# A change to a kernel

A Trainium2 kernel in raw Bass. Each change is traced through the code before it is run; then its result is given, and at the end why.

## The inputs

From the reference program:

~~~python
D_MODEL = 1024
BATCH = 1
SEQ = 1024
DEPTH = 1
DEC_BATCH = 8
DEC_SEQ = 1
PAST_LEN = 4096
PAGE_SIZE = 128
D_MIX = D_MODEL
NSA_WIDTH = D_MIX // 2
SSM_WIDTH = D_MIX - NSA_WIDTH
HEAD_DIM = 64
N_HEADS = NSA_WIDTH // HEAD_DIM
N_KV = 2
GQA = N_HEADS // N_KV
KV_WIDTH = N_KV * HEAD_DIM
N_BRANCH = 3
CMP_BLOCK = 32
SEL_BLOCK = 64
CMP_PER_SEL = SEL_BLOCK // CMP_BLOCK
N_SEL = 16
WINDOW = 512
WIN_QBLOCK = 128
SEL_QCHUNK = 32
SSM_GROUP = 16
N_SSM_GROUPS = SSM_WIDTH // SSM_GROUP
SSM_STATE = 64
N_BUCKETS = 32
MAX_DISTANCE = 128
N_MEM = 256
MEM_HEADS = 4
MEM_HEAD_DIM = 128
MEM_WIDTH = MEM_HEADS * MEM_HEAD_DIM
D_FF = -(-(8 * D_MODEL) // (3 * 256)) * 256
EPS = 1e-6
NEG = -1e30
TINY = 1e-30
FORCE = 1e4
SCALE = HEAD_DIM ** -0.5
MEM_SCALE = MEM_HEAD_DIM ** -0.5
OFF_KVC = NSA_WIDTH
OFF_KVS = OFF_KVC + 2 * KV_WIDTH
OFF_KVW = OFF_KVS + 2 * KV_WIDTH
OFF_GATE = OFF_KVW + 2 * KV_WIDTH
OFF_U = OFF_GATE + N_HEADS * N_BRANCH
IN_COLS = OFF_U + SSM_WIDTH
~~~

The reference program's inputs, by name, type and shape:

~~~text
x_prompt: float32 [1, 1024, 1024]
x_sample: float32 [8, 1, 1024]
cache_kv_cmp: float32 [1, 320, 128, 2, 2, 64]
cache_kv_sel: float32 [1, 320, 128, 2, 2, 64]
cache_kv_win: float32 [1, 8, 512, 2, 2, 64]
state_ssm_re: float32 [1, 8, 32, 64]
state_ssm_im: float32 [1, 8, 32, 64]
cache_mem_kv: float32 [1, 8, 256, 2, 4, 128]
page_table: int32 [8, 32]
mem_prompt: float32 [1, 256, 1024]
w_in: float32 [1, 1024, 1816]
w_out: float32 [1, 1024, 1024]
norm_g: float32 [1, 6, 1024]
grp_norm_g: float32 [1, 1024]
cmp_pos: float32 [1, 2, 32, 64]
cmp_proj: float32 [1, 2, 64, 64]
rel_bias: float32 [32, 8]
ssm_a_re: float32 [1, 32, 64]
ssm_a_im: float32 [1, 32, 64]
ssm_b_re: float32 [1, 32, 64, 16]
ssm_b_im: float32 [1, 32, 64, 16]
ssm_c_re: float32 [1, 32, 16, 64]
ssm_c_im: float32 [1, 32, 16, 64]
ssm_d: float32 [1, 512]
ssm_log_dt: float32 [1, 32]
glu_w: float32 [1, 512, 512]
glu_b: float32 [1, 512]
mem_norm_g: float32 [1, 1024]
xq: float32 [1, 1024, 512]
xkv: float32 [1, 1024, 1024]
xo: float32 [1, 512, 1024]
ffn_wi: float32 [1, 1024, 5632]
ffn_wo: float32 [1, 2816, 1024]
~~~

## The kernel

This version passes the check below. Parts that the changes do not touch are left out, as marked.

~~~python
from contextlib import ExitStack
from math import log, pi
import numpy as np
import concourse.bass as bass
from concourse import mybir
F32 = mybir.dt.float32
F32R = mybir.dt.float32r
I32 = mybir.dt.int32
U32 = mybir.dt.uint32
ALU = mybir.AluOpType
ACT = mybir.ActivationFunctionType
X = mybir.AxisListType.X
P = 128
# ... lines 14 to 17 left out
DB = 8
TC = T + DB
CH = 3 * P
CL = TC - 2 * CH
HD = 64
NH = 8
# ... lines 24 to 28 left out
CB = 32
# ... lines 30 to 54 left out
SC = HD ** -0.5
NEG = -1e30 / SC
FLOOR = -1e20 / SC
XSC = P ** -0.5
QS = 4
# ... lines 60 to 69 left out
def tile_units(i):
    out = [(i, 0, 0, 0, 4 * (i + 1))]
    for h in range(NH):
        out.append((i, h, 1, 0, P * (i + 1)))
        k0 = max(0, i - 4) * P
        out.append((i, h, 2, k0, P * (i + 1) - k0))
    return out
def attention_units():
    long = [u for i in range(NT - 1, NT // 2 - 1, -1) for u in tile_units(i)]
    short = [u for i in range(NT // 2) for u in tile_units(i)]
    return [unit for pair in zip(long, short) for unit in pair]
def unit_places():
    units = {u[0:3]: a for a, u in enumerate(attention_units())}
    heads = [u[0:2] for u in attention_units() if u[2] == 1]
    compressed = [u[0] for u in attention_units() if u[2] == 0]
    return units, heads, compressed
# ... lines 86 to 93 stand in the diff
        for k in group_tiles(grp):
            items += [("g", k), ("u", k)] if k > 1 else []
        items += [("o", grp, m) for m in range(0, 8, 2)]
    return items
def group_tiles(grp):
# ... lines 99 to 108 stand in the diff
LAG = 3
EARLY = 10
ACT_PAIRS = range(5, NPAIR, 2)
SAMPLE_MEM = {0: ["xR"], NT: ["xS"]}
MEM_SUMS = {2: [0], 3: [1], 4: [2], 5: [3, 4], 6: [5], 7: [6, 7]}
def residual_plan():
    order = []
    for i in range(NT + 1 + LAG):
        if i <= NT:
            order.append(("b1", i))
        if i == 1:
            order.append(("rs", 1))
        if i >= LAG:
            order.append(("f1", i - LAG))
# ... lines 123 to 128 left out
    after = {(1, 0): ["xP"], (3, 0): ["xO"], (5, 0): ["xD"], (6, 2): [("hw", 0)]}
# ... lines 130 to 148 left out
def psum_plan():
# ... lines 150 to 165 left out
    for a in range(n + AHEAD + 1):
        if a < n:
            order.append(("SC", a))
        if AHEAD <= a < n + AHEAD:
            order.append(("TR", a - AHEAD))
        if a > AHEAD:
            order.append(("PV", a - AHEAD - 1))
        order += BETWEEN.get(a, [])
    for key in TAIL:
        if key[0] == "glu":
            order += [key + (0,), key + (1,)]
        elif key[0] != "gS" and key != "halves":
            order += [key]
    order += ["gS"] + SELECTED
    order += [("n0", NT)]
# ... lines 181 to 197 left out
def hymba_step(nc, x_prompt, x_sample, cache_kv_cmp, cache_kv_sel, cache_kv_win, state_ssm_re, state_ssm_im,
               cache_mem_kv, page_table, mem_prompt, w_in, w_out, norm_g, grp_norm_g, cmp_pos, cmp_proj,
               rel_bias, ssm_a_re, ssm_a_im, ssm_b_re, ssm_b_im, ssm_c_re, ssm_c_im, ssm_d, ssm_log_dt,
               glu_w, glu_b, mem_norm_g, xq, xkv, xo, ffn_wi, ffn_wo,
# ... lines 202 to 204 left out
    AT = attention_units()
    PLACE, HEADS, COMPRESSED = unit_places()
    ctx = ExitStack()
    with ctx:
        def sb(name, shape, dt=F32):
            return ctx.enter_context(nc.sbuf_tensor(name, shape, dt))
        def sem(name):
            return ctx.enter_context(nc.semaphore(name))
# ... lines 213 to 245 left out
        def at(first, *shape):
            n = int(np.prod(shape))
            v = A[:, first:first + n]
            if len(shape) == 2:
                v = v.rearrange("p (a b) -> p a b", b=shape[1])
            elif len(shape) == 3:
                v = v.rearrange("p (a b c) -> p a b c", b=shape[1], c=shape[2])
            elif len(shape) == 4:
                v = v.rearrange("p (a b c d) -> p a b c d", b=shape[1], c=shape[2], d=shape[3])
            return v
# ... lines 256 to 260 left out
        qT = at(26720, 4, TC)
# ... lines 262 to 265 left out
        qS = exact("qS", 43296, QS, P)
# ... lines 267 to 273 left out
        NS = 4
        wring = at(33056, NS, KD, P)
# ... lines 276 to 304 left out
        turn = A[:, 46400:46400 + 17 * 64].rearrange("p (n a b j) -> p n a b j", n=17, a=2, b=2)
        apw = at(44896 + 1024, 15, 2, NPAIR)
        us3 = at(42656, NPAIR, DB)
        h0T = at(42784, 2, NPAIR, DB)
        hs = at(43040, 2, NPAIR, DB)
        yF = at(44896, 4, TC)
        SQ = at(44896, 4, TC)
        RS = at(29816, TC)
# ... lines 313 to 318 stand in the diff
        BT = at(18464, NH, T)
        far = at(37152, NH, P)
        Pm = [at(38176, T), at(40224, T // 2), at(39200, T), at(40736, T // 2)]
        PT = at(41248, 2, T)
        hank = at(30848, 2, T)
        qz = sb("qz", [P, DB, 64])
        oN = at(10272, NT, NH * HD)
        oNT = exact("oNT", 10240, NT * 4, P, dt=F32).rearrange("p (i k) t -> p i k t", k=4)
# ... lines 327 to 381 left out
        wRaw = exact("wRaw", 33056, NS, KD * P, dt=F32)
# ... lines 383 to 405 left out
        w_loaded = [sem(f"w_loaded{s}") for s in range(NS)]
# ... lines 407 to 433 left out
        kv_ready = sem("kv_ready")
        prod_ready = sem("prod_ready")
        rows_saved = sem("rows_saved")
        gat = [sem(f"gat{s}") for s in range(3)]
        posB_in = sem("posB_in")
        summ_ready = sem("summ_ready")
        pline_ready = sem("pline_ready")
        pt_in = sem("pt_in")
# ... lines 442 to 447 stand in the diff
        uT_ready = sem("uT_ready")
        qz_ready = sem("qz_ready")
        pc_ready = sem("pc_ready")
        phys_ready = sem("phys_ready")
        line_ready = sem("line_ready")
        v8_out = sem("v8_out")
        V64_in = sem("V64_in")
        hank_in = [sem(f"hank_in{s}") for s in range(2)]
        far_ready = sem("far_ready")
        k_hi = sem("k_hi")
        k_lo = sem("k_lo")
        q_hi = sem("q_hi")
        q_lo = sem("q_lo")
# ... lines 461 to 503 left out
        states_out = sem("states_out")
# ... lines 505 to 509 left out
        def full(eng, key):
            eng.wait_ge(filled, U[key] + 1)
# ... lines 512 to 526 left out
        stream = []
        wi_, wo_ = w_in[0], w_out[0]
        def weights_in(m):
            c0 = m * P if m < 4 else OFF_U + (m - 4) * P
            stream.append((wi_[:, c0:c0 + P], KD, ("in", m, 1)))
        for m in range(4, 8):
            weights_in(m)
        for m in range(8):
            stream.append((xkv[0][:, m * P:(m + 1) * P], KD, ("mk", m)))
# ... lines 536 to 546 stand in the diff
        for m in range(4):
            stream.append((xq[0][:, m * P:(m + 1) * P], KD, ("xq", m, 1)))
        first_xo = len(stream)
        for m in range(0, 8, 2):
            stream.append((xo[0][:, m * P:(m + 2) * P], 4, ("xo", m + 1, 2)))
        ffn = ffn_items()
        first_ffn = len(stream)
        for item in ffn:
            if item[0] == "o":
                tiles = group_tiles(item[1])
                src = ffn_wo[0][tiles[0] * P:(tiles[-1] + 1) * P, item[2] * P:(item[2] + 2) * P]
                stream.append((src, len(tiles), None))
            else:
                c0 = item[1] * P + (DFF if item[0] == "u" else 0)
                stream.append((ffn_wi[0][:, c0:c0 + P], KD, None))
        split = [(("wo", m), first_wo + m) for m in range(8)] + [(item, first_ffn + n) for n, item in enumerate(ffn)]
# ... lines 563 to 575 left out
        def _(sp):
            for i in range(NT + 1):
                c0, n = token_tile(i)
                src = x_prompt[0, c0:c0 + n, :] if i < NT else x_sample[:, 0, :]
                sp.dma_start(xin[0:n, i, :], src).then_inc(x_in[i], 16)
            def state_parameters():
                with nc.allow_non_contiguous_dma(reason="rows of 16 numbers"):
                    for part, src in enumerate((ssm_b_re, ssm_b_im)):
                        sp.dma_start(braw[:, part], src[0].rearrange("(j a) p i -> (a p) j i", a=2)).then_inc(b_in, 16)
                for part, src in enumerate((ssm_c_re, ssm_c_im)):
                    sp.dma_start(craw[:, 4 * part:4 * part + 4],
                                 src[0].rearrange("(q g) i p -> (g i) q p", g=8)).then_inc(c_in, 16)
                for part, src in enumerate((state_ssm_re, state_ssm_im)):
                    sp.dma_start(h0row[0:DB, part], src[0].rearrange("b g p -> b (g p)")).then_inc(c_in, 16)
            def past_parameters():
                with nc.allow_non_contiguous_dma(reason="page numbers, one for each compressed block"):
                    for b in range(DB):
                        sp.dma_start(ptc[:, b:b + 1], bass.AP(page_table.tensor, b * NPAGE, [[1, NPAGE], [0, 4], [1, 1]])).then_inc(pt_in, 16)
                sp.dma_start(ptrow[:, :], bass.AP(page_table.tensor, 0, [[NPAGE, DB], [0, NH], [1, NPAGE]])).then_inc(pt_in, 16)
                for n in range(4):
                    for c in range(2):
                        sp.dma_start(posP[32 * n:32 * n + 32, c * P:(c + 1) * P].rearrange("l (g d) -> l g d", g=2),
                                     bass.AP(cmp_pos.tensor, c * CB * HD, [[HD, CB], [0, NKV], [1, HD]])).then_inc(pos_in, 16)
                sp.wait_ge(pblk_zero, 1)
                for c in range(2):
                    for h in range(2):
                        sp.dma_start(pblk[64 * h:64 * h + 64, c, 64 * h:64 * h + 64], cmp_proj[0, c]).then_inc(pos_in, 16)
            for it, (src, kt, _) in enumerate(stream):
                if it == 2:
                    state_parameters()
                    full(sp, ("n1", 1))
                    sp.dma_start(mrow, mem_prompt[0].rearrange("(i p) d -> p i d", p=P)).then_inc(mem_in, 16)
                if it == NS:
                    past_parameters()
                if it == first_q:
                    sp.wait_ge(s5_built, 1)
                    sp.wait_ge(u_moved, 1)
                    sp.dma_start(wkv, wi_[:, NH * HD:OFF_U].rearrange("(k p) n -> p k n", p=P)).then_inc(wkv_in, 16)
                if it == first_xo + NS:
                    sp.wait_ge(qrow_ready, 1)
                    sp.dma_start(q_row, qrow[0:DB]).then_inc(qrow_out, 16)
                    sp.wait_ge(qrow_out, 16)
                    for b in range(DB):
# ... lines 619 to 639 stand in the diff
                             .rearrange("p (k n) -> p k n", n=cols_),
                             src.rearrange("(k p) n -> p k n", p=P)).then_inc(w_loaded[it % NS], 16)
        @block.tensor
        def _(pe):
            item = [0]
            def open_(key):
                if U[key] >= 4:
                    pe.wait_ge(emptied[U[key] % 4], U[key] // 4)
                return slot(key)
            def mm(out, lhsT, rhs, start=True, stop=True):
                return nc.tensor.matmul(out, lhsT=lhsT, rhs=rhs, start=start, stop=stop, skip_group_check=True)
            def tr(out, in_):
                b, n = in_.base_partition(), in_.shape[0]
                return nc.tensor.transpose(out, in_, ident[b:b + n, b:b + n])
            def add_tr(out, in_, start, stop):
                return nc.tensor.matmul(out, lhsT=in_, rhs=ident[:, :], is_transpose=True, start=start, stop=stop,
                                        skip_group_check=True)
            def next_weights():
                it = item[0]
# ... lines 659 to 665 stand in the diff
                    open_(b)
# ... lines 667 to 673 stand in the diff
                                ins = mm(outs[c], w[:, kk], r[:, c * CH:min(TC, (c + 1) * CH)], k == 0, k == last)
                                if k == last and c >= 1:
                                    ins.then_inc(filled, 1)
                            k += 1
            def exact_products(outs, wh, wl, xh, xl, first, last, chunks=range(3)):
                for n, (w, x) in enumerate(((wl, xh), (wh, xl), (wh, xh))):
                    for c in chunks:
                        ins = mm(outs[c], w, x[:, c * CH:min(TC, (c + 1) * CH)], first and n == 0, last and n == 2)
                        if last and n == 2 and c >= 1:
# ... lines 683 to 719 left out
            dense("in", range(4, 6), [KD], lambda k: hT[:, k])
# ... lines 721 to 726 left out
            dense("in", range(6, 8), [KD], lambda k: hT[:, k])
            read_out(pe, ("mn", 0))
            read_out(pe, ("mn", 1))
            for c in range(8):
                w = next_weights()
# ... lines 732 to 772 left out
            dense("in", range(4), [KD], lambda k: hT[:, k])
# ... lines 774 to 809 left out
            def compressed_branch(key):
# ... lines 811 to 819 left out
                elif key[0] == "sP":
# ... lines 821 to 825 left out
                elif key == "sc":
                    read_out(pe, ("sP", DB - 1))
                    read_out(pe, ("sP", DB - 2))
# ... lines 829 to 833 left out
                elif key == "sps":
# ... lines 835 to 837 left out
                elif key == "scT":
                    s = open_(key)
                    tr(s[:, 0:64], Pc[0:64]).then_inc(filled, 1)
                elif key == "sov":
                    read_out(pe, "scT")
# ... lines 843 to 846 left out
                elif key == "ix1":
# ... lines 848 to 850 left out
                elif key == "ix2":
                    read_out(pe, "ix1")
# ... lines 853 to 855 left out
            for a in range(n_at + AHEAD + 1):
                if a < n_at:
                    i, h, br, k0, nk = AT[a]
                    lo = 64 * (h % 2)
                    s = open_(("SC", a))
                    if br == 0:
                        for h in range(NH):
                            lo, c = 64 * (h % 2), 512 * (h % 2) + h // 2 * CB
                            ins = mm(s[:, c:c + nk], qT[lo:lo + 64, h // 2, i * P:(i + 1) * P],
                                     kcT[lo:lo + 64, h // GQ, 0:nk])
                    else:
                        n = (br - 1) * NKV + h // GQ
                        if a == 1:
                            pe.wait_ge(k_lo, 1)
                        u = HEADS.index((i, h))
                        if br == 1:
                            pe.wait_ge(q_lo, u + 1)
                        for c in range(0, nk, 512):
                            w = min(512, nk - c)
                            mm(s[:, c:c + w], qS[:, u % QS], kL[:, n, k0 + c:k0 + c + w], True, False)
                            ins = mm(s[:, c:c + w], qS[:, u % QS], kH[:, n, k0 + c:k0 + c + w], False, True)
                    ins.then_inc(filled, 1)
                t = a - AHEAD
                if 0 <= t < n_at:
# ... lines 880 to 891 left out
                if t >= 0:
# ... lines 893 to 901 left out
                    else:
                        tiles, c = nk // P, (br - 1) * P + g * HD
                        for n in range(tiles):
                            ins = mm(s[:, 0:HD], PT[:, t % 2, n * P:(n + 1) * P], vkeep[:, k0 // P + n, c:c + HD],
                                     n == 0, n == tiles - 1)
                    ins.then_inc(filled, 1)
                for key in BETWEEN.get(a, []):
                    compressed_branch(key)
            pe.wait_ge(gelu_ready, 1)
            def output_transposes(i):
                n = token_tile(i)[1]
                pe.wait_ge(on_ready, i + 1)
                s = open_(("n0", i))
                for k in range(4):
                    src = oN[:, i, k * P:(k + 1) * P] if i < NT else oS[0:DB, 0, k * P:(k + 1) * P]
                    ins = tr(s[:, k * P:k * P + n], src)
                ins.then_inc(filled, 1)
            def value_transposes(products, key, src):
                read_out(pe, products)
                s = open_(key)
                for a in range(2):
                    ins = tr(s[:, 160 * a:160 * a + P], src[:, a * P:(a + 1) * P])
# ... lines 924 to 930 stand in the diff
                    n = key[1]
                    g = n % 2
                    pe.wait_ge(gat[n % 3], 16 * GAT0[n % 3] + 16 * 2 * (n // 3 + 1))
                    s = open_(key)
                    for r in range(ROWS):
                        c = r * SK if r < 4 else 512 + (r - 4) * SK
                        ins = tr(s[0:HD, c:c + SK], gring[n % 3][0:SK, r * 256 + g * HD:r * 256 + (g + 1) * HD])
                    ins.then_inc(filled, 1)
# ... lines 939 to 969 left out
                elif key == "wU":
                    value_transposes("wO", key, wU)
                elif key[0] == "ss":
# ... lines 973 to 980 left out
                elif key[0] == "gS":
                    b0, b1 = key[1:]
                    read_out(pe, ("gT", 2 * b1 + 7))
# ... lines 984 to 992 left out
            for key in TAIL:
# ... lines 994 to 1010 left out
            read_out(pe, "sov")
            read_out(pe, "wU")
# ... lines 1013 to 1084 left out
            dense("xq", range(4), [KD], lambda k: hT[:, k])
# ... lines 1086 to 1148 left out
            def ffn_part(it, c):
                if c == 0:
                    pe.wait_ge(w_lo, NWO + it + 1)
                pe.wait_ge(h_lo, NT + 1 if c else 6)
                key = ffn[it] + (c,)
                open_(key)
                outs = [chunked(key)[:, 0], chunked(key)[:, 1], chunked(key)[:, 0]]
                for k in range(KD):
                    exact_products(outs, wH[it % 2][:, k * P:(k + 1) * P], wL[it % 2][:, k * P:(k + 1) * P],
                                   hH[:, k], hL[:, k], k == 0, k == KD - 1, range(2, 3) if c else range(2))
            xo_weights = {}
            for key in out_plan():
                if key in ("xP", "xO", "xD"):
                    sample_memory(key)
                elif key[0] == "xo":
# ... lines 1164 to 1168 left out
                    if c == 0 and m % 2 == 0:
                        xo_weights[m // 2] = next_weights().rearrange("p k n -> p (k n)")
# ... lines 1171 to 1195 left out
            for it, tile in enumerate(ffn):
                if it < 2:
                    continue
                pe.wait_ge(w_lo, NWO + it + 1)
                wh, wl = wH[it % 2], wL[it % 2]
# ... lines 1201 to 1210 left out
                tiles = group_tiles(grp)
                outs = []
                for m in (m0, m0 + 1):
# ... lines 1214 to 1216 left out
                    outs.append([chunked(a)[:, 0], chunked(a)[:, 1], chunked(b)[:, 0]])
                    if m == m0 and len(tiles) > 1:
                        pe.wait_ge(g_lo, tiles[-1])
                    for n in range(len(tiles) - 1):
                        c = n * 2 * P + (m - m0) * P
                        exact_products(outs[-1], wh[:, c:c + P], wl[:, c:c + P], gH[:, group_place(tiles[n])],
                                       gL[:, group_place(tiles[n])], n == 0, False)
                pe.wait_ge(g_lo, tiles[-1] + 1)
                n = len(tiles) - 1
                for m in range(2):
                    c = n * 2 * P + m * P
                    exact_products(outs[m], wh[:, c:c + P], wl[:, c:c + P], gH[:, group_place(tiles[n])],
                                   gL[:, group_place(tiles[n])], n == 0, True)
            last_residual()
        @block.gpsimd
        def _(pool):
# ... lines 1233 to 1268 left out
            own.then(g.tensor_scalar(tab[:, :], tab[:, :], 1.0 / SC, None, ALU.mult))
# ... lines 1270 to 1310 left out
            def weigh_line(n):
                k, b = n // DB, n % DB
                if n + 1 < 4 * DB:
                    past_line(n + 1)
                if b == 0:
                    if k:
                        pool.wait_ge(weighted, n)
                    for c in range(2):
                        pool.dma_start(posB[:, :, c * HD:(c + 1) * HD],
                                       bass.AP(cmp_pos.tensor, (c * CB + k * ROWS) * HD,
                                               [[0, P], [HD, ROWS], [1, HD]])).then_inc(posB_in, 16)
# ... lines 1322 to 1327 left out
            for n in range(2):
                weigh_line(n)
            pool.wait_ge(states_staged, 1)
            pool.dma_start(p_ssm_re[0, 0].rearrange("(j a) p -> j (a p)", a=2), st_rows[0:NPAIR]).then_inc(states_out, 16)
            pool.dma_start(p_ssm_im[0, 0].rearrange("(j a) p -> j (a p)", a=2), st_rows[NPAIR:2 * NPAIR]).then_inc(states_out, 16)
            pool.wait_ge(states_staged, 2)
            pool.dma_start(s_ssm_re[0].rearrange("b g p -> b (g p)"), sst_rows[0:DB, 0:2048]).then_inc(states_out, 16)
            pool.dma_start(s_ssm_im[0].rearrange("b g p -> b (g p)"), sst_rows[0:DB, 2048:4096]).then_inc(states_out, 16)
            read_out(pool, ("bt", NH - 1))
            for h in range(NH):
                g.affine_select(out=far[:, h], in_=BT[:, h, T - P - WIN:T - WIN], compare_op=ALU.is_gt, fill=NEG,
                                base=0, pattern=[[1, P]], channel_multiplier=-1).then_inc(far_ready, 1)
            for n in range(2, 4 * DB):
                weigh_line(n)
# ... lines 1342 to 1353 left out
            for n in range(3, 2 * DB):
                full(pool, ("gT", n - 3))
                pool.wait_ge(vs_ready, n - 2)
                gather(n)
            full(pool, ("gT", 2 * DB - 1))
# ... lines 1359 to 1387 left out
            pool.wait_ge(states_out, 64)
# ... lines 1389 to 1392 left out
        def _(act):
            own = Own(act, act_own)
            a_ = nc.scalar
            def f(out, in_, func=ACT.Copy, **kw):
                return a_.activation(out, in_, func, **kw)
# ... lines 1398 to 1435 left out
            def dense_out(stage, m, dst):
                for c in range(2):
                    key = (stage, m, c)
# ... lines 1439 to 1490 left out
            for m in range(4):
                dense_out("in", m, qT[:, m])
# ... lines 1493 to 1497 left out
            for j in range(NPAIR):
                if j in ACT_PAIRS:
                    key = ("V", j)
                    full(act, key)
                    for l in range(L4):
                        ins = f(yF[32 * (j % 4):32 * (j % 4) + 32, j // 4, l:T:L4], slot(key)[32 * l:32 * l + 32, 0:NC])
                        free(ins, key) if l == L4 - 1 else own.step(ins)
                if j >= 8:
                    h = j - 8
# ... lines 1507 to 1512 stand in the diff
            act.wait_ge(own.sem, own.n)
            act.sem_inc(states_staged, 1)
            for q_ in range(4):
                key = ("sst", q_)
                full(act, key)
                free(f(sst_rows[0:DB, q_ * D:(q_ + 1) * D], slot(key)[0:DB]), key)
            for q_ in range(4):
                read_out(act, ("sst", q_))
            act.sem_inc(states_staged, 1)
            def softmax_rows(n, src_ready, stat, x, s, scale=SC):
                act.wait_ge(src_ready, n)
                f(x, x, ACT.Exp, bias=st[0:s, 33:34], scale=scale, accum_out=st[0:s, 34:35]).then_inc(stat, 1)
            def compressed_branch(key):
# ... lines 1526 to 1531 stand in the diff
                    softmax_rows(1, pw_raw, pw_exp, Pc[0:64], 64)
                elif key == "scT":
                    full(act, key)
                    free(f(PcT, slot(key)[:, 0:64]), key)
                elif key == "sov":
                    full(act, key)
                    free(f(osT[:, 0], slot(key)[:, 0:64]), key)
                elif key == "ix1":
                    full(act, key)
                    free(f(p15[0:SLOTS], slot(key)[0:SLOTS, 0:64]), key)
            def weights_hi(n):
                item, it = split[n]
                act.wait_ge(w_loaded[it % NS], 16 * (it // NS + 1))
                if n >= 2:
                    full(act, last_unit(split[n - 2][0]))
                size = group_size(item)
# ... lines 1548 to 1563 stand in the diff
                    if br == 1 and HEADS.index((i, h)) + 2 < NT * NH:
                        queries_hi(HEADS.index((i, h)) + 2)
                t = a - AHEAD
                if 0 <= t < n_at:
                    key, keys = ("TR", t), AT[t][4]
                    full(act, key)
                    if t >= 2:
                        full(act, ("PV", t - 2))
                    rows, w = (keys, NH * P) if AT[t][2] == 0 else (P, keys)
                    free(f(PT[0:rows, t % 2, 0:w], slot(key)[0:rows, 0:w]), key)
                if a < n_at and br == 0:
                    act.wait_ge(c_raw, COMPRESSED.index(i) + 1)
                    f(Pm[a % NPM][:, 0:NH * nk], Pm[a % NPM][:, 0:NH * nk], ACT.Exp, scale=SC).then_inc(exp_ready, 1)
                elif a < n_at:
                    r = a % 8 + (40 if br == 2 and i >= 4 else 0)
                    read_out(act, ("SC", a))
                    f(Pm[a % NPM][:, 0:nk], Pm[a % NPM][:, 0:nk], ACT.Exp, bias=st[:, r:r + 1], scale=-1.0,
                      accum_out=st[:, 16 + a % 8:17 + a % 8]).then_inc(exp_ready, 1)
                for key in BETWEEN.get(a, []):
                    compressed_branch(key)
            def glu_out(m):
                for c in range(2):
                    key = ("glu", m, c)
# ... lines 1587 to 1602 left out
            def sample_tail(key):
                if key[0] == "glu":
# ... lines 1605 to 1608 left out
                elif key[0] == "gT":
# ... lines 1610 to 1620 left out
                elif key == "wO":
                    full(act, "wO")
                    free(f(wU, slot("wO")[:, 0:2 * P]), "wO")
                elif key == "wU":
                    values_out(2, key)
                elif key[0] == "ss":
# ... lines 1627 to 1634 left out
                elif key == "halves":
                    read_out(act, ("n0", NT - 1))
# ... lines 1637 to 1643 left out
            for key in TAIL:
                if key == ("glu", 2):
                    softmax_rows(2, pw_raw, pw_exp, Pw[0:64], 64)
                if key == ("ss", 0):
# ... lines 1648 to 1664 left out
            read_out(act, ("n0", NT))
# ... lines 1666 to 1829 left out
            for it, item in enumerate(ffn):
                if it < 2:
                    continue
                if it + 1 < FFN_ITEMS:
                    weights_hi(NWO + it + 1)
# ... lines 1835 to 1849 left out
        def _(dve):
# ... lines 1851 to 1966 left out
            def halves(dst):
                return [(dst(g)[64 * g:64 * g + 64], lambda x, g=g: x[64 * g:64 * g + 64]) for g in range(2)]
            for l in range(L4):
                pw = apow[:, L4 - 1 - l]
                cmul(halves(lambda g: WT[:, 0, :, 32 * l + 16 * g:32 * l + 16 * g + 16]),
                     halves(lambda g: WT[:, 1, :, 32 * l + 16 * g:32 * l + 16 * g + 16]),
# ... lines 1973 to 1985 left out
            for k in range(5):
# ... lines 1987 to 1993 left out
                cmul(halves(lambda g: CP[:, 0, :, k, 16 * g:16 * g + 16]),
                     halves(lambda g: CP[:, 1, :, k, 16 * g:16 * g + 16]),
# ... lines 1996 to 2084 left out
            for h in range(NH):
                g = h // GQ
                lo = 64 * (h % 2)
                ins = v.tensor_copy(qz[64 * g:64 * g + 64].rearrange("p b c -> p (b c)")[:, h::72],
                                    qT[lo:lo + 64, h // 2, T:TC])
                own.step(ins) if h < NH - 1 else ins.then_inc(qz_ready, 1)
            for j in range(NPAIR):
# ... lines 2092 to 2096 left out
                for l in range(L4):
                    ins = tt(yF[32 * q_:32 * q_ + 32, m, l:T:L4], slot(key)[32 * l:32 * l + 32, 0:NC],
# ... lines 2099 to 2101 left out
            for m in range(4):
                ins = v.scalar_tensor_tensor(yF[:, m, T:TC], uS[:, m], cols[:, 68 + m:69 + m],
# ... lines 2104 to 2107 left out
            def softmax_in(out, x, bias, release=None):
# ... lines 2109 to 2113 left out
                v.tensor_scalar(st[0:64, 33:34], st[0:64, 32:33], -SC, None, ALU.mult).then_inc(pw_raw, 1)
# ... lines 2115 to 2118 left out
                return v.tensor_scalar(x, x, st[0:64, 36:37], None, ALU.mult)
            def weigh_line(n):
                k = n // DB
                dve.wait_ge(gat[n % 3], 16 * (n // 3 + 1))
                dve.wait_ge(posB_in, 32 * (k + 1))
                r = gring[n % 3].rearrange("p (r c g d) -> p (r c) g d", r=ROWS, c=2, g=2)
                tt(r, r, posB.rearrange("p r (c d) -> p (r c) d", c=2).unsqueeze(2)
                   .to_broadcast([P, 2 * ROWS, NKV, HD])).then_inc(weighted, 1)
            def add_line(n):
# ... lines 2128 to 2133 stand in the diff
                    read_out(dve, ("sT", n - DB))
                    free(tt(summ[:, b], summ[:, b], slot(key)[:, 0:256], ALU.add), key)
                if k == 3:
                    read_out(dve, key)
                    dve.sem_inc(summ_ready, 1)
            def compressed_branch(key):
                if key == "sc":
                    full(dve, key)
                    dve.wait_ge(V64_in, 16)
# ... lines 2143 to 2145 left out
                    softmax_in(Pc[0:64], slot("sc")[0:64, 0:P], cbias[0:64], "sc")
                elif key == "sps":
                    softmax_out(1, Pc[0:64]).then_inc(pc_ready, 1)
                    full(dve, "sps")
                    free(v.tensor_reduce(score[0:64], slot("sps")[0:64, 0:P].rearrange("p (j a) -> p j a", a=2), X, ALU.add), "sps")
                    read_out(dve, "sps")
# ... lines 2152 to 2164 left out
                    own.settle()
                    s3 = [64, SLOTS, 64]
                    own.step(tt(onehot[0:64], bcast(pick[0:64, 0:SLOTS], s3), jota[:, :].unsqueeze(1).to_broadcast(s3), ALU.is_equal))
                    own.step(v.tensor_scalar(is62[0:64, 0:PICK], pick[0:64, 0:PICK], float(NSB - 2), None, ALU.is_equal))
                    own.settle()
                    own.then(tt(onehot[0:64], onehot[0:64], jphys[0:64].unsqueeze(1).to_broadcast(s3)))
                    v.tensor_reduce(phys[0:64, 0:SLOTS], onehot[0:64], X, ALU.add).then_inc(phys_ready, 1)
                elif key == "ix2":
                    full(dve, "ix2")
# ... lines 2174 to 2181 stand in the diff
                lo = 64 * (h % 2)
                dve.wait_ge(q_hi, u + 1)
                tt(qS[64 - lo:128 - lo, u % QS], qT[lo:lo + 64, h // 2, i * P:(i + 1) * P], qS[lo:lo + 64, u % QS],
                   ALU.subtract).then_inc(q_lo, 1)
            for u in range(2):
                queries_lo(u)
            for a in range(n_at + AHEAD + 1):
                if a < n_at:
                    i, h, br = AT[a][0:3]
                    if br == 1 and HEADS.index((i, h)) + 2 < NT * NH:
                        queries_lo(HEADS.index((i, h)) + 2)
# ... lines 2193 to 2204 left out
                if a < n_at:
                    i, h, br, k0, nk = AT[a]
                    r = a % 8
                    key = ("SC", a)
# ... lines 2209 to 2214 left out
                    start, done = -SC * FLOOR, 0
# ... lines 2216 to 2219 left out
                                     s[:, 512 * odd:512 * odd + 4 * CB].rearrange("p (h n) -> p h n", n=CB)[:, :, 0:nk],
                                     BT[:, odd::2, x0 + CB - 1::CB][:, :, 0:nk], ALU.add)
                            free(ins, key) if odd else own.step(ins)
                        own.settle()
                        read_out(dve, key)
                        cst = cst_[:, a % 2]
                        own.then(v.tensor_reduce(cst[:, 0], pm, X, ALU.max))
                        own.then(v.tensor_scalar(cst[:, 0], cst[:, 0], FLOOR, None, ALU.max))
                        tt(pm, pm, bcast(cst[:, 0], [P, NH, nk]), ALU.subtract).then_inc(c_raw, 1)
# ... lines 2229 to 2234 stand in the diff
                            start, done, bias = mx, P, bias[:, P:]
# ... lines 2236 to 2241 stand in the diff
                    own.settle()
                    if AT[t + 1][2] == 0:
                        cst = cst_[:, (t + 1) % 2]
                        own.step(v.reciprocal(cst[:, 1], cst[:, 1]))
                    else:
                        own.step(v.reciprocal(st[:, 48 + rn:49 + rn], st[:, 24 + rn:25 + rn]))
                if t >= 0:
                    i, h, br, k0, nk = AT[t]
                    key = ("PV", t)
# ... lines 2251 to 2260 left out
                    else:
                        read_out(dve, ("PV", PLACE[(i, h if br == 2 else 0, br - 1)]))
                        dve.wait_ge(dve_gate, t + 1)
                        free(v.scalar_tensor_tensor(o, p_, w, o, ALU.mult, ALU.add), key)
                if t + 1 >= 0 and t + 1 < n_at:
                    own.settle()
                    i, h, br = AT[t + 1][0:3]
                    if br == 0:
                        cst = cst_[:, (t + 1) % 2]
                        for odd in range(2):
                            ins = tt(cst[:, 2, odd::2], cst[:, 1, 4 * odd:4 * odd + 4], gates[:, i, 3 * odd::6])
                            own.step(ins) if not odd else ins.then_inc(dve_gate, 1)
# ... lines 2273 to 2280 stand in the diff
                n, c = token_tile(i)[1], 8 + 3 * i
                src = oN[:, i] if i < NT else oS[0:DB, 0]
                dve.wait_ge(on_stat, i + 1)
                own.then(v.reciprocal(st[0:n, c + 2:c + 3], st[0:n, c + 1:c + 2]))
                v.tensor_scalar(src, src, st[0:n, c + 2:c + 3], None, ALU.mult).then_inc(on_ready, 1)
            def output_features(i):
                n = token_tile(i)[1]
                key = ("n0", i)
# ... lines 2289 to 2291 left out
            def selected_values(n):
                g = n % 2
                dve.wait_ge(gat[n % 3], 16 * GAT0[n % 3] + 32 * (n // 3 + 1))
                v.tensor_copy(Vs[0:SK, n], gring[n % 3][0:SK].rearrange("p (r c) -> p r c", r=ROWS)
                              [:, :, P + g * HD:P + (g + 1) * HD]).then_inc(vs_ready, 1)
            for n in range(3):
                selected_values(n)
# ... lines 2299 to 2316 left out
            def gated_units(m):
                for c in range(2):
                    read_out(dve, ("glu", m, c))
                tt(oF[:, m], oF[:, m], yF[:, m]).then_inc(oF_ready, 1)
            def weights_lo(n):
                item, it = split[n]
                dve.wait_ge(w_hi, n + 1)
                size = group_size(item)
                wh, wl = parts_at(n)
                tt(wl[:, 0:size], wRaw[:, it % NS, 0:size], wh[:, 0:size], ALU.subtract).then_inc(w_lo, 1)
# ... lines 2327 to 2329 left out
            selected_values(3)
            for i in range(4, NT):
                output_features(i)
            gated_units(1)
            for n in (4, 5):
                selected_values(n)
            full(dve, "wS")
            softmax_in(Pw[0:64].rearrange("p (j c) -> p j c", j=4), slot("wS")[0:64, 0:512].rearrange("p (j c) -> p j c", j=4),
                       V64[:, 1:WIN + 1].rearrange("p (c j) -> p j c", j=4), "wS")
            softmax_out(2, Pw[0:64]).then_inc(pw_ready, 1)
            gated_units(2)
# ... lines 2341 to 2373 stand in the diff
            gt = gates[0:DB, NT].rearrange("b (h r) -> b h r", r=3)
            for br in range(3):
                key = "oT0" if br < 2 else "oT1"
                full(dve, key)
                ins = tt(oS[0:DB, br].rearrange("b (g h d) -> b g h d", g=NKV, h=GQ),
                         slot(key)[0:DB].rearrange("b (g r h d) -> b g r h d", g=NKV, r=2, h=GQ)[:, :, br % 2],
                         bcast(gt[:, :, br].rearrange("b (g h) -> b g h", g=NKV), [DB, NKV, GQ, HD]))
                own.step(ins) if br == 0 else free(ins, key)
# ... lines 2382 to 2389 left out
            read_out(dve, ("n0", NT))
# ... lines 2391 to 2399 left out
            for m in range(1, NWO):
                weights_lo(m)
# ... lines 2402 to 2528 left out
            for key in out_plan():
# ... lines 2530 to 2544 left out
                elif key[0] == "hw":
                    weights_lo(NWO + key[1])
# ... lines 2547 to 2550 left out
            for it, item in enumerate(ffn):
                if it < 2:
                    continue
                if it + 1 < FFN_ITEMS:
                    weights_lo(NWO + it + 1)
# ... lines 2556 to 2578 left out
_INPUTS = ["x_prompt", "x_sample", "cache_kv_cmp", "cache_kv_sel", "cache_kv_win", "state_ssm_re", "state_ssm_im",
           "cache_mem_kv", "page_table", "mem_prompt", "w_in", "w_out", "norm_g", "grp_norm_g", "cmp_pos", "cmp_proj",
           "rel_bias", "ssm_a_re", "ssm_a_im", "ssm_b_re", "ssm_b_im", "ssm_c_re", "ssm_c_im", "ssm_d", "ssm_log_dt",
           "glu_w", "glu_b", "mem_norm_g", "xq", "xkv", "xo", "ffn_wi", "ffn_wo"]
# ... lines 2583 to 2585 left out
def kernel(**inputs):
# ... lines 2587 to 2590 left out
    for name in _INPUTS:
        a = np.ascontiguousarray(inputs[name])
        arrays[f"in_{name}"] = a
        args.append(nc.dram_tensor(f"in_{name}", a.shape, mybir.dt.from_np(a.dtype), kind="ExternalInput").ap())
    for i, shape in enumerate(_OUTPUTS):
        args.append(nc.dram_tensor(f"out_{i}", shape, F32, kind="ExternalOutput").ap())
# ... lines 2597 to 2599 left out
~~~

## The check

Each version is built for the chip and then run in the instruction-level simulator with its race detector on. The run must end, and the outputs must be finite and agree with the reference within bounds. A version can fail by a data race, a semaphore race, a deadlock, NaN or inf, wrong values, a read of memory that it has not written, or a refusal by the build. The simulator fills memory that was never written with NaN and refuses most reads of bytes that still belong to an earlier tile. The race detector takes semaphore waits and drains, with what follows from them, as order. Queue order serves between TensorE's matmuls and transposes, except in the row-tile case below; on another engine it does not order a compute instruction's write after an earlier compute instruction's read, whatever the distance. It also counts as data races, when nothing orders them, two engines on one PSUM bank and 32-partition quadrant, reads included; two matmuls from different row tiles of one tiling mode into one bank and quadrant; and two Pool instructions in which different Q7 cores both read or both write the same 16 partitions, the cores being counted from each operand's start partition. A wait on an engine's compute instruction covers its earlier compute instructions. Most reads of SBUF or PSUM bytes last written under another tensor's name are refused, padding included.

## Change 1, to the kernel above

~~~diff
--- before.py
+++ after.py
@@ -86,8 +86,10 @@
 SUMS_AT = 2
 LINE_AT = {SUMS_AT + 3 * n: n for n in range(4 * DB)}
 BETWEEN = {a + 1: [("sT", n)] for a, n in LINE_AT.items()}
-BETWEEN.update({SUMS_AT + 3 * 4 * DB + 1 + 2 * b: [("sP", b)] for b in range(DB)})
-BETWEEN.update({122: ["sc"], 124: ["sps", "scT"], 127: ["sov", "ix1"], 130: ["ix2"]})
+LAST_SUM = SUMS_AT + 3 * 4 * DB
+BETWEEN.update({LAST_SUM + 1 + b: [("sP", b)] for b in range(DB)})
+BETWEEN.update({LAST_SUM + DB + n: keys for n, keys in
+                ((3, ["sc"]), (5, ["sps", "scT"]), (8, ["sov", "ix1"]), (11, ["ix2"]))})
 def ffn_items():
     items = [("g", 0), ("u", 0), ("g", 1), ("u", 1)] + [("o", 0, m) for m in range(0, 8, 2)]
     for grp in range(1, NGRP):
@@ -99,10 +101,10 @@
     return range(1 + (grp - 1) * FG, 1 + grp * FG) if grp else range(1)
 def group_place(k):
     return (k - 1) % FG
-TAIL = [("glu", 0), ("gT", 0), ("gT", 1), ("gT", 2)] + [("n0", i) for i in range(4)]
+TAIL = [("gT", 0), ("gT", 1), ("gT", 2), ("glu", 0)] + [("n0", i) for i in range(4)]
 TAIL += [("glu", 1), ("gT", 3)] + [("n0", i) for i in range(4, NT)]
 TAIL += [("wT", b) for b in range(DB)] + [("gT", 4), "wS", ("gT", 5), ("glu", 2), "wP", ("gT", 6), "wO", ("gT", 7), ("glu", 3)]
-TAIL += ["wU", ("gT", 8), ("gT", 9), ("ss", 0), ("ss", 1), "halves"] + [("gT", n) for n in range(10, 14)]
+TAIL += ["wU"] + [("gT", n) for n in range(8, 13)] + [("ss", 0), ("ss", 1), ("gT", 13), "halves"]
 TAIL += [("gS", 0, 2), ("gT", 14), ("gS", 2, 3), ("gT", 15), ("gS", 3, 4)]
 SELECTED = ["gP", "gO", "gU", "oT0", "oT1"]
 KV_AT = {4: 1, 8: 2, 13: 3, 18: 5, 22: 6, 26: 7}
@@ -313,6 +315,7 @@
         wU = at(28800, 2 * P)
         gU = at(8224, 2 * P)
         oF = at(0, 4, TC)
+        gluW = [at(2048 + 512 * m, 4, P) for m in range(4)]
         junkR = at(26720, D)
         scr = at(42400, 512)
         junk2 = at(29792, D)
@@ -442,6 +445,7 @@
         s5_built = sem("s5_built")
         s5_states = sem("s5_states")
         hs_ready = sem("hs_ready")
+        glu_in = sem("glu_in")
         rows_early = sem("rows_early")
         rows_late = sem("rows_late")
         u_moved = sem("u_moved")
@@ -536,11 +540,6 @@
         first_q = len(stream)
         for m in range(4):
             weights_in(m)
-        first_glu = len(stream)
-        for m in range(2):
-            stream.append((glu_w[0][:, m * P:(m + 1) * P], 4, ("glu", m, 1)))
-        for m in range(2, 4):
-            stream.append((glu_w[0][:, m * P:(m + 1) * P], 4, ("glu", m, 1)))
         first_wo = len(stream)
         for m in range(8):
             stream.append((wo_[:, m * P:(m + 1) * P], KD, ("wo", m, 1)))
@@ -619,21 +618,25 @@
                         sp.dma_start(qB[:, b], bass.AP(q_row.tensor, b * XH * P, [[0, P], [1, XH * P]])).then_inc(qB_in[b], 16)
                 if it - NS in split_number:
                     sp.wait_ge(w_lo, split_number[it - NS] + 1)
-                elif it == first_glu:
+                elif it == first_wo:
                     sp.wait_ge(rows_saved, 64)
                     for b in range(DB):
                         sp.dma_start(bass.AP(s_kv_win.tensor, b * WIN * 256, [[256, WIN - 1], [1, 256]]),
                                      bass.AP(cache_kv_win.tensor, (b * WIN + 1) * 256, [[256, WIN - 1], [1, 256]])).then_inc(win_stored, 16)
                     sp.dma_start(bass.AP(s_kv_win.tensor, (WIN - 1) * 256, [[WIN * 256, DB], [1, 256]]), win_row).then_inc(win_stored, 16)
+                    full(sp, "sov")
+                    for m in range(4):
+                        sp.dma_start(gluW[m], glu_w[0][:, m * P:(m + 1) * P].rearrange("(k p) n -> p k n", p=P)).then_inc(glu_in, 16)
                     full(sp, ("SC", len(AT) - 1))
-                elif it >= NS and not first_glu < it < first_glu + NS:
+                elif it >= NS and not first_wo < it < first_wo + NS:
                     full(sp, stream[it - NS][2])
-                if it == first_glu + 2:
+                if it == first_wo:
                     sp.wait_ge(win_stored, 16 * (DB + 1))
                     for b in range(DB):
                         rows = s_kv_win[0, b].rearrange("(p r) c g d -> p r c (g d)", r=4)
                         sp.dma_start(wK[:, b], rows[:, :, 0]).then_inc(nbuf_in, 16)
                         sp.dma_start(wV[:, b], rows[:, :, 1]).then_inc(nbuf_in, 16)
+                    full(sp, ("gT", 9))
                 cols_ = src.shape[1]
                 ring_slot = wRaw[:, it % NS] if it in split_number else wring[:, it % NS].rearrange("p k n -> p (k n)")
                 sp.dma_start(ring_slot[:, 0:kt * cols_]
@@ -659,7 +662,7 @@
                 item[0] += 1
                 pe.wait_ge(w_loaded[it % NS], 16 * (it // NS + 1))
                 return wring[:, it % NS]
-            def dense(stage, tiles, kts, rhs):
+            def dense(stage, tiles, kts, rhs, weights=None):
                 for m in tiles:
                     a, b = (stage, m, 0), (stage, m, 1)
                     open_(a)
@@ -667,7 +670,7 @@
                     outs = [chunked(a)[:, 0], chunked(a)[:, 1], chunked(b)[:, 0]]
                     k, last = 0, sum(kts) - 1
                     for n, kt in enumerate(kts):
-                        w = next_weights()
+                        w = weights if weights is not None else next_weights()
                         for kk in range(kt):
                             r = rhs(k)
                             for c in range(3):
@@ -924,7 +927,8 @@
                 ins.then_inc(filled, 1)
             def sample_tail(key):
                 if key[0] == "glu":
-                    dense("glu", [key[1]], [4], lambda k: yF[:, k])
+                    pe.wait_ge(glu_in, 64)
+                    dense("glu", [key[1]], [4], lambda k: yF[:, k], gluW[key[1]])
                 elif key[0] == "n0":
                     output_transposes(key[1])
                 elif key[0] == "gT":
@@ -1507,6 +1511,14 @@
                     full(act, ("bt", h))
                     free(f(BT[:, h], slot(("bt", h))), ("bt", h))
             own.settle()
+            def queries_hi(u):
+                i, h = HEADS[u]
+                lo = 64 * (h % 2)
+                if u >= QS:
+                    full(act, ("SC", PLACE[HEADS[u - QS] + (2,)]))
+                f(qS[lo:lo + 64, u % QS], qT[lo:lo + 64, h // 2, i * P:(i + 1) * P]).then_inc(q_hi, 1)
+            for u in range(2):
+                queries_hi(u)
             full(act, "st")
             own.step(f(st_rows[0:32], slot("st")[0:32, 0:P]))
             free(f(tinyf[0:32, 8:9], slot("st")[0:32, 0:1]), "st")
@@ -1526,6 +1538,8 @@
                 if key[0] == "sP":
                     b = key[1]
                     full(act, key)
+                    if b == 0:
+                        act.wait_ge(states_out, 64)
                     own.step(f(kcTs[:, b], slot(key)[:, 0:P]))
                     free(f(vcs[:, b], slot(key)[:, P:2 * P]), key)
                 elif key == "sps":
@@ -1548,16 +1562,7 @@
                 f(parts_at(n)[0][:, 0:size], wRaw[:, it % NS, 0:size]).then_inc(w_hi, 1)
             act.wait_ge(y_ready, 1)
             f(yF, yF, ACT.Gelu_apprx_tanh).then_inc(gelu_ready, 1)
-            act.wait_ge(states_out, 64)
             n_at = len(AT)
-            def queries_hi(u):
-                i, h = HEADS[u]
-                lo = 64 * (h % 2)
-                if u >= QS:
-                    full(act, ("SC", PLACE[HEADS[u - QS] + (2,)]))
-                f(qS[lo:lo + 64, u % QS], qT[lo:lo + 64, h // 2, i * P:(i + 1) * P]).then_inc(q_hi, 1)
-            for u in range(2):
-                queries_hi(u)
             for a in range(n_at + AHEAD + 1):
                 if a < n_at:
                     i, h, br, _, nk = AT[a]
@@ -2128,6 +2133,8 @@
                 k, b = n // DB, n % DB
                 key = ("sT", n)
                 full(dve, key)
+                if n == 0:
+                    dve.wait_ge(states_out, 64)
                 if k == 0:
                     free(v.tensor_copy(summ[:, b], slot(key)[:, 0:256]), key)
                 else:
@@ -2174,8 +2181,6 @@
                     free(v.tensor_scalar(line[:, :], slot("ix2")[0:SL, 0:64], 8.0, tinyf[0:SL, 2:3], ALU.mult, ALU.add), "ix2")
                     read_out(dve, "ix2")
                     dve.sem_inc(line_ready, 1)
-            dve.wait_ge(states_out, 64)
-            dve.wait_ge(far_ready, NH)
             n_at = len(AT)
             def queries_lo(u):
                 i, h = HEADS[u]
@@ -2229,6 +2234,7 @@
                     else:
                         bias = BT[:, h, x0 + k0:x0 + k0 + nk]
                         if br == 2 and i >= 4:
+                            dve.wait_ge(far_ready, NH)
                             own.then(v.tensor_tensor_reduce(out=Pm[a % NPM][:, 0:P], in0=s[:, 0:P], in1=far[:, h],
                                                             scale=-SC, scalar=start, op0=ALU.add, op1=ALU.min,
                                                             accum_out=mx))
@@ -2236,6 +2242,8 @@
                         free(v.tensor_tensor_reduce(out=Pm[a % NPM][:, done:nk], in0=s[:, done:nk], in1=bias, scale=-SC,
                                                     scalar=start, op0=ALU.add, op1=ALU.min,
                                                     accum_out=mx if not done else st[:, 40 + r:41 + r]), key)
+                if a in LINE_AT:
+                    weigh_line(LINE_AT[a])
                 if a - 2 in LINE_AT:
                     add_line(LINE_AT[a - 2])
                 if t + 1 >= 0 and t + 1 < n_at:
@@ -2273,8 +2281,6 @@
                     else:
                         tt(st[:, 56 + rn:57 + rn], st[:, 48 + rn:49 + rn], gates[:, i, 3 * h + br:3 * h + br + 1])\
                             .then_inc(dve_gate, 1)
-                if a in LINE_AT:
-                    weigh_line(LINE_AT[a])
                 for key in BETWEEN.get(a, []):
                     compressed_branch(key)
             def output_scale(i):
@@ -2341,33 +2347,34 @@
             selected_values(6)
             selected_values(7)
             gated_units(3)
-            for n in (8, 9):
+            for n in range(8, 13):
                 selected_values(n)
             read_out(dve, ("ss", 0))
             read_out(dve, ("ss", 1))
             for c in range(3):
                 columns = RS[:, c * CH:min(TC, (c + 1) * CH)]
                 own.step(v.reciprocal(columns, columns))
-                selected_values(10 + c)
+                if c < 2:
+                    selected_values(13 + c)
             for k in range(4):
                 dve.wait_ge(m_hi, 1 + k)
                 own.step(tt(mAL[:, k, 0:T].rearrange("p (i t) -> p i t", t=P), oNT[:, :, k],
                             mH[k][:, 0:T].rearrange("p (i t) -> p i t", t=P), ALU.subtract))
-            selected_values(13)
+            selected_values(15)
             own.settle()
-            for k in range(4):
+            def state_features(k):
                 v.scalar_tensor_tensor(mRaw[1 + k], oF[:, k], cols[:, 52 + k:53 + k], RS, ALU.mult, ALU.mult)\
                     .then_inc(m_ready, 1)
-                if k == 1:
-                    selected_values(14)
-            weights_lo(0)
-            selected_values(15)
             full(dve, "gS")
             two = lambda x: x.rearrange("p (a c) -> p a c", a=2)
             flatS = Ps[0:64].rearrange("p a c -> p (a c)")
             softmax_in(two(flatS), two(slot("gS")[0:64])[:, :, 0:4 * SK],
                        two(sbias[0:64].rearrange("p a c -> p (a c)")), "gS")
+            state_features(0)
             softmax_out(3, flatS).then_inc(pw_ready, 1)
+            for k in range(1, 4):
+                state_features(k)
+            weights_lo(0)
             def state_lo(k):
                 dve.wait_ge(ms_hi, 1 + k)
                 tt(mL[4 + k], mRaw[1 + k], mH[4 + k], ALU.subtract).then_inc(ms_lo, 1)
~~~

### Trace

1. Hunks in order.
 - `BETWEEN`: `sP` goes to every trip; `sc`/`sps`/`sov`/`ix1`/`ix2` move earlier.
 - `TAIL`: `gT` 0-2 precede `glu` 0; `gT` 8-12 precede `ss`; `halves` follows `gT` 13.
 - `gluW`: four 512-element tiles at 2048 of `A`; new semaphore `glu_in`.
 - Stream: the glu items leave; `first_glu` becomes `first_wo`; new waits on `sov` and `gT` 9.
 - PE `dense`: takes `weights`; `glu` waits `glu_in` 64.
 - ACT: `queries_hi` 0 and 1 move before the state rows; the `states_out` wait moves to `sP` 0.
 - DVE: the `states_out` wait moves to `add_line(0)`, `far_ready` to the first `far` read; `weigh_line` goes earlier in a trip; the tail order changes.

2. Schedule. `LAST_SUM` = 2 + 96 = 98. `LINE_AT` keys are 2, 5, ..., 95, `sT` sits at 3, ..., 96, and `sP` now at 99..106. `sc` is at 109, `sps`/`scT` at 111, `sov`/`ix1` at 114, `ix2` at 117. No key collides, so `update` drops nothing. There are 8 * 17 = 136 attention units, so all keys are inside the loop. Does `sP` 7 find its sum? `add_line(31)` runs at DVE trip 97, before trip 106. The gaps between `sc` and `ix2` are the old ones (122, 124, 127, 130). The plan and the engines iterate the same table, so PSUM unit numbers agree.

3. Index shift of the stream. Four items leave and `NS` is 4, so every later `it % NS` is unchanged. At `it == first_wo`, `it - NS` is `("in", 0)`, not a split item, so the `elif` runs. Its `full(sp, ("SC", len(AT) - 1))` comes after all four "in" products on the PE, which covers skipped trips `first_wo + 1..3`. At `first_wo + 4` the split branch waits `w_lo`. The wo slots formerly waited on each `glu`; now `full(sp, ("gT", 9))` stands before the first wo load. No printed PE step up to `gT` 9 consumes a wo weight.

4. Can the SP waits close a cycle? `sov` is at trip 114 and SC(135) later. The `wK`/`wV` loads come after SC and before the `gT` 9 wait, so the `wT` inputs are issued first. The glu loads precede SC. `gT` 9 needs gather 9, which needs `gT` 6 and `vs_ready` 7, that is selected value 6. None needs SP beyond that point.

5. `gluW` bytes: [2048, 4096) of `A`, while `oF` is [0, 4128). Does `oF` overwrite live weights? `oF[:,1]` is [1032, 2064) and touches only `gluW[0]`, whose product 0 is over. `oF[:,2]` is [2064, 3096): its first two chunks end at 2832, in tiles 0 and 1; the last chunk, 2832..3096, touches tile 2 after the second unit of product 2 is full, hence after its final matmul. `oF[:,3]` is [3096, 4128). After the first unit is full only the last matmul, `kk` = 3, remains, reading `gluW[3]` at 3968..4096. The first unit's output, 768 columns, ends at 3864. The remainder waits for the second unit. These ranges hold under the printed chunking; `glu_out`'s body is partly left out.

6. Earlier owners of [2048, 4096). The address lines are left out. The sizes suggest `kcTs` and `vcs` (1024 each) with `summ` (2048) over the 4096 columns of `sst_rows`, matching exactly the new waits at `summ` and `kcTs`. `sov` would then be the last read. `full(sp, "sov")` orders the load after it. The weights arrive under `A`, the same name as `wring`. Four DMAs give 64, and PE waits exactly 64. The Trainium skill's DMA page says only the full count proves all data landed; the total does that here.

7. Moved state waits. Pool issues four DMAs on `states_out`, total 64. Before `states_staged` it runs only `weigh_line(0)` and `(1)`, and ACT stages both without DVE loop work, so DVE waiting at trip 4 cannot stop it. Do `Pm` or `PT` collide with the pending DMA reads? They occupy 38176..43296; under the layout of step 6 they do not meet `sst_rows`. The position of `st_rows` is not printed.

8. `queries_hi` early. It reads `qT`, written by ACT's own `dense_out`; the preceding `own.settle()` waits for later `own.step` instructions, which covers those writes. `qS` is 43296..43808 while `hs` ends at 43296, so PE's pending `sst` input is untouched. Whether the source of "st" lies there is not printed. `q_hi` still counts 1, 2, 3, and DVE waits `u + 1`.

9. `far_ready`. The units begin (7,0,0), (0,0,0), (7,0,1), (0,0,1), (7,0,2), so the first far read is at trip 4. `dve.wait_ge(far_ready, NH)` stands directly before that read. `far` ends at 38176, where `Pm[0]` starts. Pool's selects need `bt` and the staged states, both produced before ACT's loop.

10. `weigh_line` placement. Its trips are 2 mod 3 and `add_line`'s are 1 mod 3, so they never swap. It follows SC(a)'s reduction, so the bank of SC(a) is freed before any stall on `gat`. `weighted` keeps its order, and PE reads it a trip later.

11. Tail cycles. Pool's gather(n) needs `gT` n-3 and selected n-3. DVE takes 8..12, then `ss`: gather 12 needs 9, available. Selected 13 needs `gT` 10, and 14 needs `gT` 11, both before `ss` on the PE. `m_hi` needs ACT's `halves`, after `gT` 13, which needs gather 13 and so selected 10, done. Selected 15 needs `gT` 12 and selected 12, done. At `("gS", 0, 2)` the unit four before `gS` is now `ss` 1, freed before `gT` 13 on ACT. No cycle.

12. `softmax_out(3)` now precedes `state_features(1)` to `(3)` and `weights_lo(0)`. If ACT waited for all of `m_ready` before its third exponent, DVE and ACT would lock. That ACT stretch is left out; `state_features(0)` set between the softmax halves fits an ACT that does the exponent first, but this remains open. RS reciprocals are settled by `own.settle()` before `state_features`.

13. Weighing. No printed line yields a fault. The residual doubts are the ACT order around `m_ready` and the unprinted owners of the `qS` and `st_rows` bytes. The riskiest new access, `oF` over `gluW`, is closed by the matmul order of step 5 and by `full` on the second unit. The forecast is that the run ends with matching outputs.

Verdict before the run: it passes the check (chance of passing: 74 in 100).

### Result

The version failed with a data race.

~~~text
RaceCondition: Single-core race (core 0)
READ(kL_51) without proper synchronization with prior op WRITE(kL_51) which is Pool instruction #88, but this READ is only synchronized with Pool instructions through #59.
Prior Instruction I-11998 :  PL TensorTensor wait:S[k_hi]>=1 out=[dt.float32r@kL_51_set:[[4096, 128], [1, 4096]]] in=[dt.float32@kTd_49_set:[[4096, 128], [1, 4096]], dt.float32r@kH_50_set:[[4096, 128], [1, 4096]]] op=AluOpType.subtract  update:S[k_lo]++1
Current Instruction I-1592 :  PE Matmult wait:S[q_lo]>=1 out=[dt.float32@PS_set:[[4096, 128], [1, 512]]] in=[dt.float32r@kL_51_set:[[4096, 128], [1, 512]], dt.float32r@qS_52_set:[[512, 128], [1, 128]]] start_tensor_calc=True stop_tensor_calc=False tile_size=(128, 128) tile_position=(0, 0) 
~~~

## Trying a fix

The PE `Matmult` I-1592 reads `kL`, which Pool instruction #88 writes by `TensorTensor`, raising `k_lo`; the read is ordered only behind Pool #59. The PE's `pe.wait_ge(k_lo, 1)` sits in the `else` of `br == 0`, under `if a == 1`. Step 9 lists unit 1 as (0,0,0), so trip 1 takes the other branch and the wait is never issued. Formerly `dve.wait_ge(far_ready, NH)` stood before `queries_lo`, so `q_lo` likely carried #88 along, the selects following it on Pool. Moving that wait to the first `far` read removed this cover; it is the line that set off the fault. The repair must make the PE really wait on `k_lo` before unit 2. Placed before SC(0), outside the branch test, the wait also orders the first two units' `Pm` writes behind #88, whatever bytes its inputs own.

~~~diff
--- before.py
+++ after.py
@@ -861,4 +861,6 @@
                     i, h, br, k0, nk = AT[a]
                     lo = 64 * (h % 2)
+                    if a == 0:
+                        pe.wait_ge(k_lo, 1)
                     s = open_(("SC", a))
                     if br == 0:
@@ -869,6 +871,4 @@
                     else:
                         n = (br - 1) * NKV + h // GQ
-                        if a == 1:
-                            pe.wait_ge(k_lo, 1)
                         u = HEADS.index((i, h))
                         if br == 1:
~~~

The PE issues the wait on trip 0, so every read of `kL` follows #88, and every read of `kH` follows the `k_hi` that #88 waited for. One increment meets a count of 1. Pool reached this point before the DVE loop in the passing version, so a cycle is unlikely. The risk is a second dependency that the old `far_ready` or `states_out` waits covered on trips 0 to 3, or the tail order left open in step 12. Chance of passing: 70 in 100.

The patched version passed the check.

The run confirms that a wait which executes closes the fault; the patched version was not run on a chip. The patch cures the fault but over-orders: units 0 and 1 read no `kL`, so their overlap with Pool's write is given up. For `kL` and `kH` a wait inside the `else` arm at trip 2 is early enough. Whether the input bytes of #88 also leave the first two units' `Pm` writes free cannot be read from the printed lines. "Must make the PE really wait" is too strong: DVE waiting on `k_lo` before `queries_lo(0)` would serve. Pool's place before the loop was guessed from left-out lines. That the `far_ready` line "is the line that set off the fault" is also more than the runs show: the change moved the `states_out` waits of ACT and DVE behind the first queries too, and no run tried either move alone.

## Why change 1 failed

The check's rule decides the case: only waits and drains, with what follows from them, give order between engines. A wait in an arm that its trip does not take orders nothing. Before the change, the wait on the `far` selects ahead of `queries_lo(0)` stood in for it, likely by way of Pool's program order. The Trainium skill's architecture page calls unsynchronized concurrent access a real hazard, so a chip could read stale `kL` too (not run).

The trace in hindsight. Step 9 went wrong. It was content that "`dve.wait_ge(far_ready, NH)` stands directly before that read", which comes after `queries_lo(0)` and `queries_lo(1)` and so gives their `q_lo` nothing, and never followed the removed wait through `queries_lo` and `q_lo` to the PE. Its own list of units, set against `if a == 1`, shows the `k_lo` wait to be unreachable. Step 8 followed only `q_hi`, to the DVE; it did not go on to `q_lo` and to the other operands of the score matmuls, `kL` and `kH`. Step 7 likewise asked only about the state bytes, not about what else the moved `states_out` waits ordered.

Step 13's "No printed line yields a fault" is therefore false. Step 12's open question about `m_ready` does not bear on the result: the patched version keeps those lines and ran to the end in the simulator. The address ranges of step 5 and the unit count of step 11 recount correctly.

To carry over. When a wait is moved later, follow every increment that came after it to the engines that rely on it, and list what else it ordered for them. A wait that seems to cover the same data counts only if its branch condition holds on the trip where it stands.
